# A change to a kernel

A Trainium2 kernel in Tile. Each change is traced through the code before it is run; then its result is given, and at the end why.

## The inputs

From the reference program:

~~~python
D_MODEL = 1024
BATCH = 1
SEQ = 256
DEPTH = 2
CONV_DIM = 512
CONV_WIDTH = 3
NSA_HEADS = 8
NSA_GROUPS = 2
HEADS_PER_GROUP = NSA_HEADS // NSA_GROUPS
HEAD_DIM = 64
ROT_DIM = HEAD_DIM // 4
ROPE_THETA = 500000.0
CMP_BLOCK = 32
CMP_STRIDE = 16
CMP_HIDDEN = 256
SLC_BLOCK = 64
N_SELECT = 16
WINDOW = 512
MEM_LEN = 256
MEM_HEADS = 4
MEM_HEAD_DIM = 128
D_FF = 2816
Q_BLOCK = 128
EPS = 1e-6
NEG = -1e30
BIG = 1e30
SPLIT_SIZES = (CONV_DIM, CONV_DIM, CONV_DIM, NSA_HEADS * HEAD_DIM, 6 * NSA_GROUPS * HEAD_DIM, 3 * NSA_HEADS, MEM_HEADS * MEM_HEAD_DIM, 3 * D_MODEL)
MIX_IN = 3 * CONV_DIM + NSA_HEADS * HEAD_DIM + 6 * NSA_GROUPS * HEAD_DIM + 3 * NSA_HEADS + MEM_HEADS * MEM_HEAD_DIM + 3 * D_MODEL
kernel_name = 'hybrid_conv_nsa_memory_macaron_block'
~~~

The reference program's inputs, by name, type and shape:

~~~text
x: float32 [1, 256, 1024]
mem: float32 [1, 256, 1024]
positions: int32 [1, 256]
ffn1_norm_pre: float32 [2, 1024]
ffn1_norm_post: float32 [2, 1024]
ffn1_w_in: float32 [2, 1024, 5632]
ffn1_w_out: float32 [2, 2816, 1024]
mix_norm_pre: float32 [2, 1024]
mix_norm_post: float32 [2, 1024]
mem_norm: float32 [2, 1024]
w_mix_in: float32 [2, 1024, 6424]
conv_w: float32 [2, 3, 512]
cmp_pos_k: float32 [2, 32, 64]
cmp_pos_v: float32 [2, 32, 64]
cmp_k_w1: float32 [2, 2048, 256]
cmp_k_b1: float32 [2, 256]
cmp_k_w2: float32 [2, 256, 64]
cmp_v_w1: float32 [2, 2048, 256]
cmp_v_b1: float32 [2, 256]
cmp_v_w2: float32 [2, 256, 64]
w_mem_kv: float32 [2, 1024, 1024]
w_branch_conv: float32 [2, 512, 1024]
w_branch_nsa: float32 [2, 512, 1024]
w_branch_mem: float32 [2, 512, 1024]
w_mix_out: float32 [2, 1024, 1024]
ffn2_norm_pre: float32 [2, 1024]
ffn2_norm_post: float32 [2, 1024]
ffn2_w_in: float32 [2, 1024, 5632]
ffn2_w_out: float32 [2, 2816, 1024]
~~~

## The kernel

This version passes the check below. Parts that the changes do not touch are left out, as marked.

~~~python
import math
from contextlib import ExitStack
import concourse.bass as bass
import concourse.tile as tile
from concourse import mybir
from concourse._compat import with_exitstack
from concourse.masks import make_identity
import concourse._compat as _compat
def _warn_once_fixed(msg, *args, **kwargs):
    kwargs.pop("level", None)
    pass
_compat.warn_once_per_call_stack = _warn_once_fixed
# ... lines 13 to 22 left out
OP = mybir.AluOpType
AX = mybir.AxisListType
P = 128
D = 1024
DEPTH = 2
DFF = 2816
EPS = 1e-6
NEG = -1e30
LEAD = 3
AHEAD = 3
LOADS = 7
WBUFS = 8
# ... lines 35 to 50 stand in the diff
def _pieces(value, bits, count):
    out = []
    for _ in range(count):
        e = math.floor(math.log2(abs(value)))
        q = 2.0 ** (e - bits + 1)
        piece = math.floor(value / q) * q
        out.append(piece)
        value -= piece
        if value == 0.0:
            break
    return out
class Nothing:
# ... lines 63 to 66 left out
    def __getitem__(self, key):
# ... lines 68 to 70 left out
def view(ap, off, dims):
    if isinstance(ap, Nothing):
        return ap
    return bass.AP(tensor=ap.tensor, offset=ap.offset + off, ap=[list(ap.ap[0])] + [list(d) for d in dims])
def f32(ap):
    return ap.bitcast(F32)
def trunk_kernel(tc: tile.TileContext, a, out: bass.AP):
    with ExitStack() as ctx:
        def pool(name, bufs, **kw):
            return ctx.enter_context(tc.tile_pool(name=name, bufs=bufs, **kw))
        pools = dict(
            consts=pool("consts", 1), rawp=pool("rawp", RAWBUFS), wp=pool("wp", WBUFS), gp=pool("gp", GBUFS),
            gbp=pool("gbp", GAINS), tp=pool("tp", TBUFS), sp_pool=pool("sp", 2),
# ... lines 84 to 89 left out
def program(nc, pools, a, out, plan):
    dry = plan is None
    consts, rawp, wp, gp, gbp = (pools[k] for k in ("consts", "rawp", "wp", "gp", "gbp"))
    tp, sp_pool, psa, pst = (pools[k] for k in ("tp", "sp_pool", "psa", "pst"))
    class Small:
        @staticmethod
        def tile(shape, dt, name, bufs=None):
            n = 1
            for d in shape[1:]:
                n *= d
            if bufs is not None:
                return sp_pool.tile(shape, dt, name=name, bufs=bufs)
            if n <= 8:
                return sp_pool.tile(shape, dt, name=name, tag="n", bufs=24)
            return sp_pool.tile(shape, dt, name=name, tag="m", bufs=MBUFS)
    sp = Small
    def bank(name):
        return psa.tile([P, 512], F32, name=name, tag="a")
    def tbank():
        return pst.tile([P, 512], F32, name="pt", tag="t")
    def gtile(name, dt=F32):
        return gp.tile([P, 1024], dt, name=name, tag="g")
# ... lines 112 to 117 stand in the diff
    ident = consts.tile([P, P], F32, name="ident")
    if not dry:
        make_identity(nc, ident)
    ident_r = consts.tile([P, P], F32R, name="ident_r")
    nc.vector.tensor_copy(ident_r, ident)
    mhalf = consts.tile([P, 1], F32, name="mhalf")
    nc.gpsimd.memset(mhalf, -0.5)
    phalf = consts.tile([P, 1], F32, name="phalf")
# ... lines 126 to 131 stand in the diff
    loads, splits = [], []
    deferred = []
    serial = [0]
    def ask(kind, key, parts=None):
        if dry:
            if key not in found:
                found[key] = [now[0], kind, key, parts, 0]
                order.append(found[key])
            found[key][4] += 1
            return nc if kind == "g" else [nc, nc]
        if key not in ready:
            fetch(key)
        return ready[key]
    def unit(key, parts):
        hi, lo = ask("w", key, parts)
        later(0, lambda: drop("w", key))
        return hi, lo
    def drop(kind, key):
        if not dry:
            left[key] -= 1
            if left[key] == 0:
                free[kind] += 1
    def gain(name, l, t):
        return ask("g", (name, l, t))
    def load(item):
        _, kind, key, parts, _ = item
        if kind == "g":
            free["g"] -= 1
            g = gbp.tile([P, D], F32, name="gB")
            nc.sync.dma_start(g, a[key[0]][key[1]].partition_broadcast(P))
            ready[key] = g
# ... lines 163 to 188 stand in the diff
        while splits and splits[0][0][0] <= now[0] + AHEAD and free["w"] > 0:
# ... lines 190 to 196 stand in the diff
        for item in list(loads):
            if item[0] > now[0] + LOADS or not any(room.values()):
                break
            kind = "g" if item[1] == "g" else "raw"
            room[kind] = room[kind] and free[kind] > 0
            if room[kind]:
                load(item)
                loads.remove(item)
    def fetch(key):
        while key not in ready:
            if splits and (splits[0][0][2] == key or free["raw"] == 0):
                split_unit()
            else:
                item = loads.pop(0)
                if item[1] == "g" and item[2] != key:
                    raise RuntimeError(f"no room for {key} before {item[2]}")
                load(item)
                if item[1] != "g":
                    continue
    def advance():
        now[0] += 1
        for item in sorted([d for d in deferred if d[0] <= now[0]], key=lambda d: d[:2]):
            deferred.remove(item)
            item[2]()
        prefetch()
    def later(delay, fn):
        serial[0] += 1
        deferred.append((now[0] + delay, serial[0], fn))
    prologue = []
    left = {}
    if not dry:
        loads.extend(plan)
        left.update({item[2]: item[4] for item in plan})
    def mm3(ps, xh, xl, wh, wl, start, stop, skip=False):
# ... lines 231 to 244 stand in the diff
        if scale is None:
            nc.scalar.copy(hi, ps)
            nc.vector.tensor_sub(lo, ps, f32(hi))
        else:
            nc.scalar.activation(hi, ps, AF.Copy, scale=scale)
            nc.vector.scalar_tensor_tensor(lo, ps, scale, f32(hi), op0=OP.mult, op1=OP.subtract)
    def transpose4(src, c0, n=4):
        pt = tbank()
        for j in range(n):
            nc.tensor.transpose(pt[:, j * P:(j + 1) * P], src[:, c0 + j * P:c0 + (j + 1) * P], ident)
        return pt
    def sumsq(halves):
        ss2 = sp.tile([P, 2], F32, name="ss2")
        for i in range(2):
            junk = ttile("junk")
            nc.scalar.activation(junk[:, :512], halves[i], AF.Square, accum_out=ss2[:, i:i + 1])
# ... lines 261 to 263 left out
    def rpow(ss, factor):
        v = sp.tile([P, 1], F32, name="nv")
        k = 1.0 / (D * factor * factor)
        nc.vector.tensor_scalar(v, ss, D * EPS, k, op0=OP.add, op1=OP.mult)
        r = sp.tile([P, 1], F32, name="nr")
        nc.gpsimd.tensor_tensor(r, v, mhalf, op=OP.pow)
        return r
    def transpose_split(h, scale, hi, lo, half):
        pt = transpose4(h, half * 512)
        evac_split(hi[:, half * 512:(half + 1) * 512], lo[:, half * 512:(half + 1) * 512], pt, scale)
# ... lines 274 to 290 stand in the diff
        nc.gpsimd.tensor_copy(rs[:, 0:1], r)
        nc.gpsimd.tensor_tensor(rs[:, 1:2], r, phalf, op=OP.mult)
        nc.gpsimd.tensor_tensor(rs[:, 2:3], rs[:, 1:2], r, op=OP.mult)
        nc.gpsimd.tensor_tensor(rs[:, 3:4], r, peighth, op=OP.mult)
        yield NORM_B
        return tokens_last(hi, lo), [rs[:, i:i + 1] for i in range(4)]
    def postnorm(y, t, key, factor, last=False):
        g = gain(*key)
        ss = sumsq(y)
        tmp = [ttile(f"pn{i}") for i in range(2)]
        for i in range(2):
            sl = slice(i * 512, (i + 1) * 512)
            nc.vector.tensor_tensor(tmp[i][:, :512], y[i], g[:, sl], op=OP.mult)
        drop("g", key)
        r = rpow(ss, factor)
        yield NORM_C
        for i in range(2):
            sl = slice(i * 512, (i + 1) * 512)
            nc.vector.scalar_tensor_tensor(x[t][:, sl], tmp[i][:, :512], r, x[t][:, sl],
                                           op0=OP.mult, op1=OP.add)
            if last:
# ... lines 312 to 318 stand in the diff
            nc.scalar.activation(th[:, :n], pa[:, :n], AF.Tanh, scale=r_half)
            nc.vector.scalar_tensor_tensor(th[:, :n], th[:, :n], 1.0, pa[:, :n], op0=OP.add, op1=OP.mult)
            nc.vector.scalar_tensor_tensor(th[:, :n], th[:, :n], r2_half, pb[:, :n], op0=OP.mult, op1=OP.mult)
            def finish_gate():
                pt = transpose4(th, 0, n // P)
# ... lines 324 to 349 stand in the diff
                    lo[:, i * 512:(i + 1) * 512], k == 0, k == 21)
            yield 0
        yield from postnorm(y, t, (f"ffn{which}_norm_post", l, t), 0.5, which == 2 and l == DEPTH - 1)
    dmask = consts.tile([P, P], F32, name="dmask")
    cmadd = consts.tile([P, 2, 16], F32, name="cmadd")
    cm01 = consts.tile([P, 2, 16], F32, name="cm01")
    bmask = consts.tile([P, 8], F32, name="bmask")
    cosT = consts.tile([P, 2, 8], F32, name="cosT")
    sinT = consts.tile([P, 2, 8], F32, name="sinT")
    smallT = consts.tile([P, 96], F32, name="smallT")
    vz = [consts.tile([P, 1024], F32R, name=f"vz{t}") for t in range(2)]
    def setup():
# ... lines 362 to 378 left out
        posi = consts.tile([P, 2], I32, name="posi")
        nc.gpsimd.dma_start(posi, a["positions"].rearrange("o (t p) -> p (o t)", p=P))
        posf = consts.tile([P, 2], F32, name="posf")
        nc.vector.tensor_copy(posf, posi)
        freq = consts.tile([P, 8], F32, name="freq")
        for j, v in enumerate(INV_FREQ):
            nc.gpsimd.memset(freq[:, j:j + 1], v)
        ang = consts.tile([P, 16], F32, name="ang")
        for t in range(2):
            nc.vector.tensor_scalar(ang[:, t * 8:(t + 1) * 8], freq, posf[:, t:t + 1], None, op0=OP.mult)
        kk = consts.tile([P, 16], F32, name="kk")
        kh = consts.tile([P, 16], F32, name="kh")
        big, big256 = 1.5 * 2.0 ** 23, 1.5 * 2.0 ** 31
        nc.vector.tensor_scalar(kk, ang, 1.0 / (2.0 * math.pi), None, op0=OP.mult)
        nc.vector.tensor_scalar(kk, kk, big, None, op0=OP.add)
        nc.vector.tensor_scalar(kk, kk, -big, None, op0=OP.add)
        nc.vector.tensor_scalar(kh, kk, big256, None, op0=OP.add)
        nc.vector.tensor_scalar(kh, kh, -big256, None, op0=OP.add)
        nc.vector.tensor_sub(kk, kk, kh)
        for c in _pieces(2.0 * math.pi, 8, 5):
            for q in (kh, kk):
                nc.vector.scalar_tensor_tensor(ang, q, -c, ang, op0=OP.mult, op1=OP.add)
# ... lines 401 to 403 left out
        nc.scalar.activation(kk, ang, AF.Sin, scale=0.5)
        nc.vector.tensor_mul(kk, kk, kk)
        nc.vector.tensor_scalar(cosT.rearrange("p t j -> p (t j)"), kk, -2.0, 1.0, op0=OP.mult, op1=OP.add)
        stage = ttile("stage")
# ... lines 408 to 414 left out
        pt = tbank()
        nc.tensor.transpose(pt[:, :96], stage[0:96, 0:P], ident[0:96, 0:96])
        nc.vector.tensor_copy(smallT, pt[:, :96])
    shared = {}
    def begin_layer(l):
        if l == 0:
            setup()
        S = shared[l] = {"ymem": None, "ynsa": [None] * 2, "o": [None] * 2, "parts": [0, 0],
                         "om": [None] * 2, "mparts": 0, "KC": None,
                         "kd": [None] * 2, "gt": [None] * 2, "QT": [None] * 2, "qm": [None] * 2}
        add(("mem", l), memory(l))
    def memory(l):
        S = shared[l]
        H = []
        for mt in range(2):
# ... lines 430 to 447 stand in the diff
        for mt in range(2):
            nc.scalar.activation(ks[mt][:, :512], ps[mt], AF.Copy, scale=H[mt][1][0])
        yield 2
        ps = [bank("acc") for _ in range(2)]
        kh = gtile("kmh", F32R)
        kl = gtile("kml", F32R)
        S["km"] = (kh.rearrange("p (h m) -> p h m", h=4), kl.rearrange("p (h m) -> p h m", h=4))
        for mt in range(2):
            pt = transpose4(ks[mt], 0)
            v = pt.rearrange("p (h m) -> p h m", h=4)
            evac_split(S["km"][0][:, :, mt * P:(mt + 1) * P], S["km"][1][:, :, mt * P:(mt + 1) * P], v)
        yield from products(512)
        S["vm"] = []
        for mt in range(2):
            vm = gtile("vm", F32R)
            evac_split(vm[:, 0:512], vm[:, 512:1024], ps[mt], H[mt][1][0])
            S["vm"].append(vm)
    def rope(src, n, t, write):
        A = sp.tile([P, n, 2, 8], F32, name=f"ra{n}")
        B = sp.tile([P, n, 2, 8], F32, name=f"rb{n}")
        c = view(cosT, t * 8, [[0, n], [0, 2], [1, 8]])
        s = view(sinT, t * 8, [[0, n], [0, 2], [1, 8]])
        nc.gpsimd.tensor_tensor(A, src, c, op=OP.mult)
        nc.gpsimd.tensor_tensor(B, src, s, op=OP.mult)
        write(A, B)
    def kv_first(t, l, ps, r):
        S = shared[l]
        if t == 0:
            S["G"] = [ttile(f"G{i}") for i in range(2)]
            S["KT"] = (gtile("KTh", F32R), gtile("KTl", F32R))
        kvs = ttile("kvs")
        v = kvs[:, 0:384].rearrange("p (x c) -> p x c", x=2)
        src = ps[:, 0:256].rearrange("p (x c) -> p x c", x=2)
        nc.scalar.activation(v[:, :, 0:128], src, AF.Copy, scale=r[0])
        nc.vector.tensor_scalar(v[:, :, 128:192], src[:, :, 0:64], r[0], None, op0=OP.mult)
        kd = ttile("kd")
        S["kd"][t] = kd
        dup_in(kd, 0, ps, 256, r)
        vpad(t, 0, ps, 384, r)
        def turn():
            pt = tbank()
            for i in range(2):
                nc.tensor.transpose(pt[:, i * 256:i * 256 + P], kvs[:, i * 192:i * 192 + 128], ident)
                nc.tensor.transpose(pt[:, i * 256 + P:i * 256 + 2 * P], kvs[:, i * 192 + 64:i * 192 + 192], ident)
            for i in range(2):
                G = S["G"][i]
                for half in range(2):
                    col = t * P + 1 - half
                    pr = slice(64 * half, 64 * half + 64)
                    for g in range(2):
                        which = g if half == 0 else 1 - g
                        eng = nc.scalar.copy if g == 0 else nc.vector.tensor_copy
                        eng(G[pr, g * 260 + col:g * 260 + col + P],
                            pt[pr, i * 256 + which * P:i * 256 + (which + 1) * P])
        later(2, turn)
# ... lines 503 to 505 left out
    def vpad(t, var, ps, c0, r):
        hi = view(vz[t], var * 512, [[192, 2], [1, 64]])
        lo = view(vz[t], var * 512 + 256, [[192, 2], [1, 64]])
        src = view(ps, c0, [[64, 2], [1, 64]])
        evac_split(hi, lo, src, r[0])
    def kv_second(t, l, ps, r):
        S = shared[l]
        kd = S["kd"][t]
        dup_in(kd, 1, ps, 0, r)
        vpad(t, 1, ps, 128, r)
        gt = sp.tile([P, 24], F32, name="gt", bufs=2)
        nc.scalar.activation(gt, ps[:, 256:280], AF.Tanh, scale=r[1])
        nc.vector.tensor_scalar(gt, gt, 0.5, 0.5, op0=OP.mult, op1=OP.add)
        S["gt"][t] = gt
        def write(A, B):
            for half in range(2):
                dst = view(kd, half * 8, [[128, 4], [64, 2], [1, 8]])
                ia = view(A, half * 8, [[16, 4], [0, 2], [1, 8]])
                ib = view(B, (1 - half) * 8, [[16, 4], [0, 2], [1, 8]])
                nc.gpsimd.tensor_tensor(dst, ia, ib, op=OP.add if half else OP.subtract)
        rope(view(kd, 0, [[128, 4], [8, 2], [1, 8]]), 4, t, write)
        def turn():
            pt = transpose4(kd, 0).rearrange("p (v k) -> p v k", v=4)
            kth = S["KT"][0].rearrange("p (v k) -> p v k", v=4)
            ktl = S["KT"][1].rearrange("p (v k) -> p v k", v=4)
            evac_split(kth[:, :, t * P:(t + 1) * P], ktl[:, :, t * P:(t + 1) * P], pt)
        later(3, turn)
    def q_part(t, l, ps, r):
        S = shared[l]
        qs = ttile("qs")
        nc.scalar.activation(qs[:, :512], ps, AF.Copy, scale=r[3])
        q3 = qs[:, :512].rearrange("p (h d) -> p h d", h=8)
        qr = sp.tile([P, 8, 16], F32, name="qr")
        def write(A, B):
            nc.gpsimd.tensor_tensor(qr[:, :, 0:8], A[:, :, 0, :], B[:, :, 1, :], op=OP.subtract)
            nc.gpsimd.tensor_tensor(qr[:, :, 8:16], A[:, :, 1, :], B[:, :, 0, :], op=OP.add)
        rope(view(qs, 0, [[64, 8], [8, 2], [1, 8]]), 8, t, write)
        qe = gtile("qe", F32R)
        QT = [gtile("QT0", F32R), gtile("QT1", F32R)]
        e = qe.rearrange("p (h v d) -> p h v d", h=8, v=2)
        nc.scalar.copy(e[:, :, 0, :], q3)
        nc.vector.tensor_sub(e[:, :, 1, :], q3, f32(e[:, :, 0, :]))
        S["QT"][t] = [q.rearrange("p (h t) -> p h t", h=8) for q in QT]
        def turn(i):
            def go():
                for half in range(2):
                    pt = tbank()
                    for j in range(4):
                        c = half * 4 + j
                        nc.tensor.transpose(pt[:, j * P:(j + 1) * P].bitcast(F32R), qe[:, c * P:(c + 1) * P], ident_r)
                    dst = QT[i][:, half * 512:(half + 1) * 512]
                    if half == 0:
                        nc.scalar.copy(dst, pt)
                    else:
                        nc.vector.tensor_copy(dst, pt)
                if i == 0:
                    nc.scalar.copy(e[:, :, 0, 0:16], qr)
                    nc.vector.tensor_sub(e[:, :, 1, 0:16], qr, f32(e[:, :, 0, 0:16]))
            return go
        later(2, turn(0))
        later(4, turn(1))
# ... lines 567 to 573 left out
    def nsa_attention(t, l, var, g):
        S = shared[l]
        QT = S["QT"][t][1]
        KT = [k.rearrange("p (v k) -> p v k", v=4) for k in S["KT"]]
        gt = S["gt"][t]
        nk = t + 1
# ... lines 580 to 603 left out
        r = recip_gate(sums, 4, view(gt, g * 12 + 1 + var, [[3, 4]]))
        for u in range(nk):
            for i in range(hp):
                c = u * hp + i
                nc.vector.tensor_scalar(pu[u][:, i], pu[u][:, i], r[:, c:c + 1], None, op0=OP.mult)
        yield ATT_C
        for kt in range(nk):
            pt = tbank()
            for c in range(4):
                nc.tensor.transpose(pt[:, c * P:(c + 1) * P], pu[c // hp][:, c % hp, kt * P:(kt + 1) * P], ident)
            ph, pl = ttile("ph", F32R), ttile("pl", F32R)
# ... lines 615 to 618 left out
            accumulate(t, l, 1, [(None, st, mv[:, :512]) for st, mv in ((vh, ph), (vh, pl), (vl, ph))], kt == nk - 1)
    def accumulate(t, l, part, products, last):
        S = shared[l]
        first = S["o"][t] is None
        if first:
            S["o"][t] = bank("o")
        o = S["o"][t]
        if last:
            S["parts"][t] += 1
        closing = last and S["parts"][t] == 5
        for n, (i, st, mv) in enumerate(products):
            dst = o if i is None else o[:, i * P:(i + 1) * P]
            nc.tensor.matmul(dst, lhsT=st, rhs=mv, start=(first and (n == 0)),
                             stop=(closing and n == len(products) - 1), skip_group_check=True)
        if closing:
            y = gtile("ynsa", F32R)
            evac_split(y[:, 0:512], y[:, 512:1024], o)
            S["ynsa"][t] = y
    def compress(l, i):
        S = shared[l]
# ... lines 639 to 643 left out
        F = ttile("F")
        Fv = F[:, :512].rearrange("p (m n) -> p m n", m=16)
        pos = view(smallT, base + 16 * i, [[1, 16], [0, 15]])
        nc.gpsimd.memset(F[:, :512], 0.0)
        for g in range(2):
            nc.vector.tensor_tensor(Fv[:, :, g * 16:g * 16 + 15], view(G, g * 260 + 1, [[2, 16], [16, 15]]), pos,
                                    op=OP.add)
        FHL = gtile("FHL", F32R)
        Fr = FHL.rearrange("p (m v n) -> p m v n", m=16, v=2)
        nc.scalar.copy(Fr[:, :, 0], Fv)
        nc.vector.tensor_sub(Fr[:, :, 1], Fv, f32(Fr[:, :, 0]))
        yield 2
# ... lines 656 to 662 stand in the diff
                nc.tensor.matmul(z[0:64, 0:256], lhsT=FHL[:, m * 64:(m + 1) * 64], rhs=hi[:, c:c + 256],
                                 start=(m == 0), stop=False, skip_group_check=True)
                nc.tensor.matmul(z[0:32, 0:256], lhsT=FHL[:, m * 64:m * 64 + 32], rhs=lo[:, c:c + 256],
                                 start=False, stop=(m == 15), skip_group_check=True)
            yield 1
        zc = ttile("zc")
        nc.scalar.copy(zc[0:64, 0:256], z[0:64, 0:256])
        yield 1
        zt = tbank()
        for ht in range(2):
            nc.tensor.transpose(zt[:, ht * 64:(ht + 1) * 64], zc[0:64, ht * P:(ht + 1) * P], ident[0:64, 0:64])
# ... lines 674 to 678 left out
        nc.vector.tensor_tensor(zs, zs, zv[:, :, 32:64], op=OP.add)
        u1 = sp.tile([P, 2, 32], F32, name="u1")
        nc.vector.tensor_mul(u1, zs, zs)
        nc.vector.tensor_scalar(u1, u1, 0.044715, 1.0, op0=OP.mult, op1=OP.add)
        nc.vector.tensor_mul(u1, u1, zs)
        nc.scalar.activation(u1, u1, AF.Tanh, scale=math.sqrt(2.0 / math.pi))
        nc.vector.tensor_scalar(u1, u1, 0.5, 0.5, op0=OP.mult, op1=OP.add)
        nc.vector.tensor_mul(u1, u1, zs)
        if i == 0:
            w2r = ttile("w2r", F32R)
            wh = w2r[:, 0:256].rearrange("p (k v d) -> p k v d", k=2, v=2)
            wl = w2r[:, 256:512].rearrange("p (k v d) -> p k v d", k=2, v=2)
            src = view(w2s, 0, [[64, 2], [0, 2], [1, 64]])
            nc.scalar.copy(wh, src)
            nc.vector.tensor_sub(wl, src, f32(wh))
            gh = sp.tile([P, 2, 32], F32R, name="gh")
            gl = sp.tile([P, 2, 32], F32R, name="gl")
            nc.scalar.copy(gh, u1)
            nc.vector.tensor_sub(gl, u1, f32(gh))
            yield CMP
            ps = bank("kc")
            for ht in range(2):
                h2, l2 = wh[:, ht].rearrange("p a d -> p (a d)"), wl[:, ht].rearrange("p a d -> p (a d)")
                mm3(ps[:, 0:32], h2, l2, gh[:, ht], gl[:, ht], ht == 0, ht == 1)
# ... lines 703 to 705 left out
        else:
            wh = sp.tile([P, 2, 64], F32R, name="w2vh")
            wl = sp.tile([P, 2, 64], F32R, name="w2vl")
            nc.scalar.copy(wh, w2s)
            nc.vector.tensor_sub(wl, w2s, f32(wh))
            gr = ttile("gr", F32R)
            out_v = gr[:, 0:256].rearrange("p (a i n) -> p a i n", a=4, i=4)
            out_l = gr[:, 256:512].rearrange("p (a i n) -> p a i n", a=4, i=4)
            src = view(u1, 0, [[16, 4], [0, 4], [1, 16]])
            nc.scalar.copy(out_v, src)
# ... lines 716 to 729 left out
            for j, sv in enumerate((f32(vf), vlo)):
                dst = vbd[:, j * 512:(j + 1) * 512].rearrange("p (i g d) -> p i g d", i=4, g=2)
# ... lines 732 to 735 left out
    def cmp_attention(t, l):
        S = shared[l]
        QT = S["QT"][t][0]
# ... lines 739 to 749 left out
        nc.vector.tensor_tensor(sc, sc, view(nm, 0, [[1, 8], [0, 16]]), op=OP.add)
# ... lines 751 to 755 left out
        nc.vector.tensor_tensor(sc, sc, view(r, 0, [[1, 8], [0, 16]]), op=OP.mult)
# ... lines 757 to 768 left out
    def mem_query(t, l, ps, r):
        S = shared[l]
        qs = ttile("qms")
        nc.scalar.activation(qs[:, :512], ps, AF.Copy, scale=r[0])
        def turn():
            pt = transpose4(qs, 0)
            qT = gtile("qmT", F32R)
            evac_split(qT[:, 0:512], qT[:, 512:1024], pt)
            S["qm"][t] = qT
            if t == 1:
                S["ymT"] = [gtile("ymemh", F32R), gtile("ymeml", F32R)]
                for u in range(2):
                    add(("memory", l), mem_attention(l, u))
        later(2, turn)
    def mem_attention(l, u):
        S = shared[l]
        kmh, kml = S["km"]
        scale = 128.0 ** -0.5
# ... lines 787 to 815 left out
        for kt in range(2):
            pt = tbank()
            for i in range(2):
                for t in range(2):
                    c = i * 2 + t
                    nc.tensor.transpose(pt[:, c * P:(c + 1) * P], pm[t][0][:, i, kt * P:(kt + 1) * P], ident)
            ph, pl = ttile("phm", F32R), ttile("plm", F32R)
# ... lines 823 to 825 left out
            for i in range(2):
                h = 2 * u + i
                vh, vl = vm[:, h * P:(h + 1) * P], vm[:, 512 + h * P:512 + (h + 1) * P]
                for n, (st, mv) in enumerate(((vh, ph), (vh, pl), (vl, ph))):
# ... lines 830 to 832 left out
        y = [t[:, u * 512:(u + 1) * 512] for t in S["ymT"]]
        evac_split(y[0], y[1], o)
        S["mparts"] += 1
        if S["mparts"] == 2:
            S["ymem"] = True
    def conv_part(t, l, u_s, c_ps, r):
        S = shared[l]
        v = ttile("v")
        nc.vector.scalar_tensor_tensor(v[:, :512], c_ps, r[0], u_s[:, :512], op0=OP.mult, op1=OP.mult)
        cT = ttile("cT")
        def turn():
            pt = transpose4(v, 0)
            vT = tp.tile([P, 4, 130], F32, name="vT", tag="tmp")
            if t == 0:
                nc.gpsimd.memset(vT[:, :, 0:2], 0.0)
                S["carry"] = sp.tile([P, 4, 2], F32, name="carry", bufs=1)
            else:
                nc.gpsimd.tensor_copy(vT[:, :, 0:2], S["carry"])
            nc.scalar.copy(vT[:, :, 2:130], pt.rearrange("p (c s) -> p c s", c=4))
            if t == 0:
                nc.gpsimd.tensor_copy(S["carry"], vT[:, :, 128:130])
            base = l * 48 + 32
            for c in range(4):
                dst = cT[:, c * P:(c + 1) * P]
                w = [smallT[:, base + 4 * i + c:base + 4 * i + c + 1] for i in range(3)]
                nc.vector.tensor_scalar(dst, vT[:, c, 2:130], w[2], None, op0=OP.mult)
                nc.vector.scalar_tensor_tensor(dst, vT[:, c, 1:129], w[1], dst, op0=OP.mult, op1=OP.add)
                nc.vector.scalar_tensor_tensor(dst, vT[:, c, 0:128], w[0], dst, op0=OP.mult, op1=OP.add)
        later(2, turn)
        return cT
    def conv_out(cT, b_ps, r, put):
        bs = ttile("bs")
        nc.scalar.activation(bs[:, :512], b_ps, AF.Copy, scale=r[0])
        def turn():
            pt = transpose4(bs, 0)
            nc.vector.tensor_tensor(cT[:, :512], cT[:, :512], pt, op=OP.mult)
            y = gtile("yconv", F32R)
            nc.scalar.copy(y[:, 0:512], cT[:, :512])
# ... lines 871 to 885 stand in the diff
    def add(key, task):
        counts[key] = counts.get(key, 0) + 1
        pending.append((key, task))
    def background():
        while pending and len(lanes) < LANES:
            key, task = pending.pop(0)
            lanes.append([now[0], key, task])
        for lane in lanes:
            if lane[0] <= now[0]:
                try:
                    lane[0] = now[0] + next(lane[2])
                except StopIteration:
                    counts[lane[1]] -= 1
                    lanes.remove(lane)
                return True
        return False
    def done(key):
# ... lines 903 to 955 stand in the diff
            transpose_split(merged, 0.5, mh, ml, half)
        mT = tokens_last(mh, ml)
# ... lines 958 to 964 stand in the diff
            yield 0
        yield from postnorm(y, t, ("mix_norm_post", l, t), 1.0)
    def stream(t):
        for l in range(DEPTH):
            yield from ffn(t, l, 1)
            yield from mixer(t, l)
            yield from ffn(t, l, 2)
    streams = [stream(0), stream(1)]
    resume, blocked, steps, live = [0, 0], [None, None], [0, 0], [True, True]
    prefetch()
    while any(live):
        for t in range(2):
            if blocked[t] is not None and blocked[t]():
                blocked[t] = None
        able = [t for t in range(2) if live[t] and blocked[t] is None and resume[t] <= now[0]]
# ... lines 980 to 1001 left out
_INS = ['x', 'mem', 'positions', 'ffn1_norm_pre', 'ffn1_norm_post', 'ffn1_w_in', 'ffn1_w_out',
        'mix_norm_pre', 'mix_norm_post', 'mem_norm', 'w_mix_in', 'conv_w',
        'cmp_pos_k', 'cmp_pos_v', 'cmp_k_w1', 'cmp_k_b1', 'cmp_k_w2', 'cmp_v_w1', 'cmp_v_b1', 'cmp_v_w2',
        'w_mem_kv', 'w_branch_conv', 'w_branch_nsa', 'w_branch_mem', 'w_mix_out',
        'ffn2_norm_pre', 'ffn2_norm_post', 'ffn2_w_in', 'ffn2_w_out']
def kernel(**inputs):
# ... lines 1008 to 1010 left out
    from concourse import mybir as _mybir
    from concourse.bass_utils import run_bass_kernel_spmd as _run
# ... lines 1013 to 1024 left out
~~~

## The check

Each version is built for the chip and then run in the instruction-level simulator with its race detector on. The run must end, and the outputs must be finite and agree with the reference within bounds. A version can fail by a data race, a semaphore race, a deadlock, NaN or inf, wrong values, a read of memory that it has not written, or a refusal by the build. The simulator fills memory that was never written with NaN and refuses most reads of bytes that still belong to an earlier tile. Tile gives a tile its slot at its first write; tiles of one tag take their slots in the order in which the code first writes them, while other ready work may be reordered; a deadlock over slots is found when the kernel is built.

## Change 1, to the kernel above

~~~diff
--- before.py
+++ after.py
@@ -35,16 +35,17 @@
 MBUFS = 7
 ORDER = 0, 2, 1
 ATT_0 = 6
-GAINS = 3
+GAINS = 2
 RAWBUFS = 4
 GBUFS = 19
 TBUFS = 8
 ABUFS = 6
 LANES = 3
-NORM_A, NORM_B, NORM_C = 2, 1, 1
+NORM_B, NORM_C = 1, 1
 SILU = 3
 CMP = 4
 ATT_A, ATT_B, ATT_C, ATT_D = 1, 3, 1, 3
+PRE = ("ffn1_norm_pre", "mix_norm_pre", "ffn2_norm_pre", "mem_norm")
 INV_FREQ = [float.fromhex(v) for v in (
     "0x1.0p+0", "0x1.8d275ep-3", "0x1.341190p-5", "0x1.ddee9cp-8",
     "0x1.72ba44p-10", "0x1.1f91f0p-12", "0x1.be2188p-15", "0x1.5a0f4ep-17")]
@@ -112,6 +113,9 @@
     def ttile(name, dt=F32):
         return tp.tile([P, 520], dt, name=name, tag="tmp")
     x = [consts.tile([P, D], F32, name=f"x{t}") for t in range(2)]
+    gstage = consts.tile([64, P], F32, name="gstage")
+    for i, name in enumerate(PRE):
+        nc.scalar.dma_start(gstage[i * 16:(i + 1) * 16], a[name].rearrange("l (k p) -> (l k) p", p=P))
     for half in range(2):
         sl = slice(half * 512, (half + 1) * 512)
         nc.sync.dma_start(x[0][:, sl], a["x"][0, 0:P, sl])
@@ -126,6 +130,10 @@
     nc.gpsimd.memset(phalf, 0.5)
     peighth = consts.tile([P, 1], F32, name="peighth")
     nc.gpsimd.memset(peighth, 0.125)
+    gT = consts.tile([P, 64], F32, name="gT")
+    gt_ps = tbank()
+    nc.tensor.transpose(gt_ps[:, :64], gstage, ident[0:64, 0:64])
+    nc.vector.tensor_copy(gT, gt_ps[:, :64])
     now = [0]
     order, found, ready = [], {}, {}
     free = {"raw": RAWBUFS, "w": WBUFS, "g": GAINS}
@@ -163,26 +171,48 @@
             return
         free["raw"] -= 1
         raw = rawp.tile([P, 1024], F32, name="raw")
-        width = 0
-        for off, dims, (name, l, k0, nk, c0, n) in parts:
+        segments = []
+        for off, step, name, l, k0, nk, c0, n, gains in parts:
+            dims = [[step, nk], [1, n]] if nk > 1 else [[1, n]]
             if name == "w_branch_nsa":
                 for g in range(2):
                     src = a[name][l, g * 256 + k0 * 64:g * 256 + (k0 + nk) * 64, c0:c0 + n]
-                    nc.sync.dma_start(view(raw[g * 64:(g + 1) * 64], off, dims), src.rearrange("(i d) n -> d i n", d=64))
+                    if nk > 1:
+                        src = src.rearrange("(i d) n -> d i n", d=64)
+                    nc.sync.dma_start(view(raw[g * 64:(g + 1) * 64], off, dims), src)
             else:
                 src = a[name][l, k0 * P:(k0 + nk) * P, c0:c0 + n]
-                nc.sync.dma_start(view(raw, off, dims), src.rearrange("(k p) n -> p k n", p=P))
-            width += dims[0][1] * dims[1][1]
-        splits.append((item, raw, width))
+                if nk > 1:
+                    src = src.rearrange("(k p) n -> p k n", p=P)
+                nc.sync.dma_start(view(raw, off, dims), src)
+            for i in range(nk):
+                segments.append([off + i * step, n, None if gains is None else gain_col(gains, l, k0 + i)])
+        segments.sort(key=lambda v: v[0])
+        merged = []
+        for seg in segments:
+            if merged and merged[-1][2] == seg[2] and merged[-1][0] + merged[-1][1] == seg[0]:
+                merged[-1][1] += seg[1]
+            else:
+                merged.append(seg)
+        splits.append((item, raw, merged))
     def split_unit():
-        item, raw, width = splits.pop(0)
+        item, raw, segments = splits.pop(0)
         free["w"] -= 1
         hi = wp.tile([P, 1024], F32R, name="whi")
         lo = wp.tile([P, 1024], F32R, name="wlo")
-        nc.scalar.copy(hi[:, :width], raw[:, :width])
-        nc.vector.tensor_sub(lo[:, :width], raw[:, :width], f32(hi[:, :width]))
+        for off, n, col in segments:
+            h, w, v = hi[:, off:off + n], lo[:, off:off + n], raw[:, off:off + n]
+            if col is None:
+                nc.scalar.copy(h, v)
+                nc.vector.tensor_sub(w, v, f32(h))
+            else:
+                g = gT[:, col:col + 1]
+                nc.scalar.activation(h, v, AF.Copy, scale=g)
+                nc.vector.scalar_tensor_tensor(w, v, g, f32(h), op0=OP.mult, op1=OP.subtract)
         ready[item[2]] = [hi, lo]
         free["raw"] += 1
+    def gain_col(name, l, k):
+        return PRE.index(name) * 16 + l * 8 + k
     def prefetch():
         if dry:
             return
@@ -190,7 +220,6 @@
             split_unit()
         if now[0] == 0 and not prologue:
             prologue.append(True)
-            load(loads.pop(0))
             load(loads.pop(0))
             nc.sync.dma_start(x[1], a["x"][0, P:2 * P, :])
         room = {"raw": True, "g": True}
@@ -231,14 +260,32 @@
         nc.tensor.matmul(ps, lhsT=xh, rhs=wh, start=start, stop=False, skip_group_check=skip)
         nc.tensor.matmul(ps, lhsT=xh, rhs=wl, start=False, stop=False, skip_group_check=skip)
         nc.tensor.matmul(ps, lhsT=xl, rhs=wh, start=False, stop=stop, skip_group_check=skip)
-    def chunk(hT, name, l, c0, n):
+    def product(hT, name, l, cols, gains):
+        ps = [bank("acc") for _ in cols]
+        joined = len(cols) == 2 and cols[0][0] + cols[0][1] == cols[1][0]
+        for k in range(8):
+            if joined:
+                parts = [(0, 0, name, l, k, 1, cols[0][0], cols[0][1] + cols[1][1], gains)]
+            else:
+                parts = [(i * cols[0][1], 0, name, l, k, 1, c, n, gains) for i, (c, n) in enumerate(cols)]
+            hi, lo = unit((name, l, cols[0][0], k), parts)
+            off = 0
+            for (_, n), p in zip(cols, ps):
+                mm3(p[:, :n], hT[0][:, k], hT[1][:, k], hi[:, off:off + n], lo[:, off:off + n], k == 0, k == 7)
+                off += n
+            yield 0
+        return ps
+    def product2(ps, x2, hi, lo, n, k0, first, last):
+        for kk in range(2):
+            k = k0 + kk
+            mm3(ps[:, :n], x2[0][:, k], x2[1][:, k], hi[:, kk * n:(kk + 1) * n], lo[:, kk * n:(kk + 1) * n],
+                first and kk == 0, last and kk == 1)
+    def halves(hT, name, l, key, parts, gains):
         ps = bank("acc")
         for u in range(4):
-            hi, lo = unit((name, l, c0, u), [(0, [[n, 2], [1, n]], (name, l, 2 * u, 2, c0, n))])
-            for kk in range(2):
-                k = 2 * u + kk
-                mm3(ps[:, :n], hT[0][:, k], hT[1][:, k], hi[:, kk * n:(kk + 1) * n],
-                    lo[:, kk * n:(kk + 1) * n], k == 0, k == 7)
+            hi, lo = unit((name, l, key, u), [(i * n, 512, name, l, 2 * u, 2, c, n, gains)
+                                              for i, (c, n) in enumerate(parts)])
+            product2(ps, hT, hi, lo, 512, 2 * u, u == 0, u == 3)
             yield 0
         return ps
     def evac_split(hi, lo, ps, scale=None):
@@ -274,17 +321,10 @@
     def tokens_last(hi, lo):
         r = "p (k t) -> p k t"
         return hi.rearrange(r, k=8), lo.rearrange(r, k=8)
-    def prenorm(src, key):
-        g = gain(*key)
-        h = gtile("h")
-        for half in range(2):
-            sl = slice(half * 512, (half + 1) * 512)
-            nc.vector.tensor_mul(h[:, sl], src[:, sl], g[:, sl])
-        drop("g", key)
-        yield NORM_A
+    def prenorm(src):
         hi, lo = gtile("hThi", F32R), gtile("hTlo", F32R)
         for half in range(2):
-            transpose_split(h, None, hi, lo, half)
+            transpose_split(src, None, hi, lo, half)
         ss = sumsq([src[:, 0:512], src[:, 512:1024]])
         rs = sp.tile([P, 4], F32, name="rs", bufs=6)
         r = rpow(ss, 1.0)
@@ -312,7 +352,7 @@
                 nc.sync.dma_start(out[0, t * P:(t + 1) * P, sl], x[t][:, sl])
     def ffn(t, l, which):
         w_in, w_out = f"ffn{which}_w_in", f"ffn{which}_w_out"
-        hT, (_, r_half, r2_half, _) = yield from prenorm(x[t], (f"ffn{which}_norm_pre", l, t))
+        hT, (_, r_half, r2_half, _) = yield from prenorm(x[t])
         gT = [None] * 6
         def gate(j, n, pa, pb):
             th = ttile("th")
@@ -324,26 +364,17 @@
                 gT[j] = gtile("gT", F32R)
                 evac_split(gT[j][:, 0:n], gT[j][:, 512:512 + n], pt[:, :n])
             later(SILU, finish_gate)
+        pre = f"ffn{which}_norm_pre"
         for j in range(5):
-            pa = yield from chunk(hT, w_in, l, j * 512, 512)
-            pb = yield from chunk(hT, w_in, l, DFF + j * 512, 512)
+            pa, pb = yield from product(hT, w_in, l, [(j * 512, 512), (DFF + j * 512, 512)], pre)
             gate(j, 512, pa, pb)
-        ps = bank("acc")
-        for u in range(4):
-            hi, lo = unit((w_in, l, "last", u), [
-                (0, [[512, 2], [1, 256]], (w_in, l, 2 * u, 2, 2560, 256)),
-                (256, [[512, 2], [1, 256]], (w_in, l, 2 * u, 2, DFF + 2560, 256))])
-            for kk in range(2):
-                k = 2 * u + kk
-                mm3(ps, hT[0][:, k], hT[1][:, k], hi[:, kk * 512:(kk + 1) * 512],
-                    lo[:, kk * 512:(kk + 1) * 512], k == 0, k == 7)
-            yield 0
+        ps = yield from halves(hT, w_in, l, "last", [(2560, 256), (DFF + 2560, 256)], pre)
         gate(5, 256, ps[:, 0:256], ps[:, 256:512])
         y = [bank("y0"), bank("y1")]
         for k in range(22):
             if k == 12 and t == 0 and which == 1:
                 begin_layer(l)
-            hi, lo = unit((w_out, l, k), [(0, [[1024, 1], [1, 1024]], (w_out, l, k, 1, 0, 1024))])
+            hi, lo = unit((w_out, l, k), [(0, 0, w_out, l, k, 1, 0, 1024, None)])
             gt, c = gT[k // 4], (k % 4) * P
             for i in range(2):
                 mm3(y[i], gt[:, c:c + P], gt[:, 512 + c:512 + c + P], hi[:, i * 512:(i + 1) * 512],
@@ -430,18 +461,14 @@
             m = gtile("m")
             nc.sync.dma_start(m, a["mem"][0, mt * P:(mt + 1) * P, :])
             yield 3
-            H.append((yield from prenorm(m, ("mem_norm", l, mt))))
+            H.append((yield from prenorm(m)))
         yield 6
         ps = [bank("acc") for _ in range(2)]
         def products(c0):
             for u in range(4):
-                hi, lo = unit(("w_mem_kv", l, c0, u), [(0, [[512, 2], [1, 512]], ("w_mem_kv", l, 2 * u, 2, c0, 512))])
+                hi, lo = unit(("w_mem_kv", l, c0, u), [(0, 512, "w_mem_kv", l, 2 * u, 2, c0, 512, "mem_norm")])
                 for mt in range(2):
-                    hT = H[mt][0]
-                    for kk in range(2):
-                        k = 2 * u + kk
-                        mm3(ps[mt], hT[0][:, k], hT[1][:, k], hi[:, kk * 512:(kk + 1) * 512],
-                            lo[:, kk * 512:(kk + 1) * 512], k == 0, k == 7)
+                    product2(ps[mt], H[mt][0], hi, lo, 512, 2 * u, u == 0, u == 3)
                 yield 1
         yield from products(0)
         ks = [ttile("ks") for _ in range(2)]
@@ -656,7 +683,7 @@
         z = bank("z")
         w1 = f"cmp_{nm}_w1"
         for u in range(4):
-            hi, lo = unit((w1, l, u), [(0, [[256, 4], [1, 256]], (w1, l, 4 * u, 4, 0, 256))])
+            hi, lo = unit((w1, l, u), [(0, 256, w1, l, 4 * u, 4, 0, 256, None)])
             for mm in range(4):
                 m = 4 * u + mm
                 c = mm * 256
@@ -871,15 +898,13 @@
             nc.vector.tensor_sub(y[:, 512:1024], cT[:, :512], f32(y[:, 0:512]))
             put(y)
         later(2, turn)
-    def branch(yT, name, l, n0):
-        ps = bank("br")
-        yh, yl = yT
-        for u in range(2):
-            hi, lo = unit((name, l, n0, u), [(0, [[512, 2], [1, 512]], (name, l, 2 * u, 2, n0, 512))])
-            for kk in range(2):
-                k = 2 * u + kk
-                mm3(ps, yh[:, k], yl[:, k],
-                    hi[:, kk * 512:(kk + 1) * 512], lo[:, kk * 512:(kk + 1) * 512], k == 0, k == 3)
+    def branch(yT, name, l):
+        ps = [bank("br") for _ in range(2)]
+        for k in range(4):
+            hi, lo = unit((name, l, k), [(0, 0, name, l, k, 1, 0, 1024, None)])
+            for i in range(2):
+                mm3(ps[i], yT[0][:, k], yT[1][:, k], hi[:, i * 512:(i + 1) * 512], lo[:, i * 512:(i + 1) * 512],
+                    k == 0, k == 3)
             yield 0
         return ps
     pending, lanes, counts = [], [], {}
@@ -903,53 +928,52 @@
         return counts.get(key, 0) == 0
     def mixer(t, l):
         S = shared[l]
-        hT, r = yield from prenorm(x[t], ("mix_norm_pre", l, t))
-        ps = yield from chunk(hT, "w_mix_in", l, 2048, 512)
-        kv_first(t, l, ps, r)
-        ps = yield from chunk(hT, "w_mix_in", l, 2560, 280)
-        kv_second(t, l, ps, r)
+        hT, r = yield from prenorm(x[t])
+        pre = "mix_norm_pre"
+        pa, pb = yield from product(hT, "w_mix_in", l, [(2048, 512), (2560, 280)], pre)
+        kv_first(t, l, pa, r)
+        kv_second(t, l, pb, r)
         if t == 1:
             for i in range(2):
                 add(("cmp", l), compress(l, i))
-        ps = yield from chunk(hT, "w_mix_in", l, 1536, 512)
-        q_part(t, l, ps, r)
+        pa, pb = yield from product(hT, "w_mix_in", l, [(1536, 512), (2840, 512)], pre)
+        q_part(t, l, pa, r)
         def attend():
             for var in range(2):
                 for g in range(2):
                     add(("nsa", l, t), nsa_attention(t, l, var, g))
         later(ATT_0, attend)
-        ps = yield from chunk(hT, "w_mix_in", l, 2840, 512)
-        mem_query(t, l, ps, r)
-        ps = yield from chunk(hT, "w_mix_in", l, 0, 512)
+        mem_query(t, l, pb, r)
+        pa, pb = yield from product(hT, "w_mix_in", l, [(0, 512), (1024, 512)], pre)
         u_s = ttile("us")
-        nc.scalar.activation(u_s[:, :512], ps, AF.Copy, scale=r[0])
-        ps = yield from chunk(hT, "w_mix_in", l, 1024, 512)
-        cT = conv_part(t, l, u_s, ps, r)
-        ps = yield from chunk(hT, "w_mix_in", l, 512, 512)
+        nc.scalar.activation(u_s[:, :512], pa, AF.Copy, scale=r[0])
+        cT = conv_part(t, l, u_s, pb, r)
+        ps = yield from halves(hT, "w_mix_in", l, "bg", [(512, 512)], pre)
         made = []
         conv_out(cT, ps, r, made.append)
         merged = gtile("merged")
         for b in ORDER:
             name = ("w_branch_conv", "w_branch_nsa", "w_branch_mem")[b]
+            pg = yield from product(hT, "w_mix_in", l, [(3352 + b * 1024, 512), (3864 + b * 1024, 512)], pre)
+            th = [ttile("gth") for _ in range(2)]
             for n in range(2):
-                pg = yield from chunk(hT, "w_mix_in", l, 3352 + b * 1024 + n * 512, 512)
-                th = ttile("gth")
-                nc.scalar.activation(th[:, :512], pg, AF.Tanh, scale=r[1])
-                if b == 2:
-                    yield ("until", lambda: S["ymem"] is not None)
-                    yT = [v.rearrange("p (k s) -> p k s", k=4)[:, :, t * P:(t + 1) * P] for v in S["ymT"]]
+                nc.scalar.activation(th[n][:, :512], pg[n], AF.Tanh, scale=r[1])
+            if b == 2:
+                yield ("until", lambda: S["ymem"] is not None)
+                yT = [v.rearrange("p (k s) -> p k s", k=4)[:, :, t * P:(t + 1) * P] for v in S["ymT"]]
+            else:
+                if b == 1:
+                    yield ("until", lambda: S["ynsa"][t] is not None)
+                both = (made[0] if b == 0 else S["ynsa"][t]).rearrange("p (v k s) -> p v k s", v=2, k=4)
+                yT = (both[:, 0], both[:, 1])
+            pb = yield from branch(yT, name, l)
+            for n in range(2):
+                dst = merged[:, n * 512:(n + 1) * 512]
+                if b == ORDER[0]:
+                    nc.vector.scalar_tensor_tensor(dst, th[n][:, :512], 1.0, pb[n], op0=OP.add, op1=OP.mult)
                 else:
-                    if b == 1:
-                        yield ("until", lambda: S["ynsa"][t] is not None)
-                    both = (made[0] if b == 0 else S["ynsa"][t]).rearrange("p (v k s) -> p v k s", v=2, k=4)
-                    yT = (both[:, 0], both[:, 1])
-                pb = yield from branch(yT, name, l, n * 512)
-                dst = merged[:, n * 512:(n + 1) * 512]
-                if b == 0:
-                    nc.vector.scalar_tensor_tensor(dst, th[:, :512], 1.0, pb, op0=OP.add, op1=OP.mult)
-                else:
-                    nc.vector.scalar_tensor_tensor(th[:, :512], th[:, :512], 1.0, pb, op0=OP.add, op1=OP.mult)
-                    nc.vector.tensor_add(dst, dst, th[:, :512])
+                    nc.vector.scalar_tensor_tensor(th[n][:, :512], th[n][:, :512], 1.0, pb[n], op0=OP.add, op1=OP.mult)
+                    nc.vector.tensor_add(dst, dst, th[n][:, :512])
         yield NORM_C
         mh, ml = gtile("mThi", F32R), gtile("mTlo", F32R)
         for half in range(2):
@@ -958,7 +982,7 @@
         yield NORM_B
         y = [bank("y0"), bank("y1")]
         for k in range(8):
-            hi, lo = unit(("w_mix_out", l, k), [(0, [[1024, 1], [1, 1024]], ("w_mix_out", l, k, 1, 0, 1024))])
+            hi, lo = unit(("w_mix_out", l, k), [(0, 0, "w_mix_out", l, k, 1, 0, 1024, None)])
             for i in range(2):
                 mm3(y[i], mT[0][:, k], mT[1][:, k], hi[:, i * 512:(i + 1) * 512],
                     lo[:, i * 512:(i + 1) * 512], k == 0, k == 7)
~~~

### Trace

1. Hunks in order.
 - Constants: `GAINS` 3 to 2, `NORM_A` removed, `PRE` added.
 - Prologue: `gstage` [64, 128], four DMAs; one transpose through a `tbank()` into `gT` [128, 64].
 - `load`/`split_unit`: new part tuples, per-segment scaling by a `gT` column; one fewer load in the prologue.
 - `product`, `product2`, `halves` replace `chunk`; `product` holds two "acc" banks (tag "a").
 - `prenorm`: no gain multiply, no `h` tile, no `NORM_A` wait.
 - `ffn`, `memory`, `compress`: new unit calls.
 - `branch`: two "br" banks, 1024-wide units.
 - `mixer`: column pairs; two `gth` tiles (tag "tmp"); `kv_first` and `kv_second` now called together, likewise `q_part` and `mem_query`.

2. Gain table. `a[name].rearrange("l (k p) -> (l k) p", p=P)` gives 2*8 = 16 rows of 128, at partitions 0, 16, 32, 48. All 64 rows are written before the transpose in program order, and Tile orders the DMAs with it. Output is 128 partitions by 64 fp32 columns, inside one bank. Column `PRE.index(name)*16 + l*8 + k` holds gain[l, k*128+p], which is the weight row on partition p. For `mix_norm_pre`, l=1, k=7 the column is 31, the last of its block. The local `gT = [None] * 6` in `ffn` shadows only inside `ffn`; `split_unit` sees the table.

3. Scaling. `nc.scalar.activation(h, v, AF.Copy, scale=g)` takes a [128,1] scale from SBUF, which the Trainium skill's ScalarE page allows. `scalar_tensor_tensor(w, v, g, f32(h), mult, subtract)` then leaves raw*g - hi. Both tensor inputs and the scalar start at partition 0, so the quadrant hang does not arise. The product (x·g)W equals x(gW), so the algebra holds; the mean square is still taken from `src`.

4. Parts. For (2048,512),(2560,280), 2048+512 = 2560, so the pair is joined: one segment of 792, read as `hi[:, 0:512]` and `hi[:, 512:792]`. For j=0 in `ffn`, 0+512 is not 2816, so two parts sit at 0 and 512 with the same gain column and merge to 1024. "last": segments 0, 512, 256, 768 of 256 sort and merge into (0,512,k) and (512,512,k+1), matching `product2` with n=512. `compress`: step 256, four rows, merged to 1024. `w_branch_nsa`, k=3: rows g*256+192 to g*256+256 on 64 partitions, the old layout. No index fault.

5. Gains. Only `postnorm` asks for them now, one key per stream. Two slots hold the two streams' post gains, and the next pair comes a whole sublayer later. The prologue's single `load(loads.pop(0))` now takes the first weight, since no gain precedes it. Closed.

6. Accumulation flags. Trip k=0 gives start on the first of three matmuls into each bank, k=7 gives stop on the last; the two banks are separate tiles, so no `first_mm` clears the other's bits. `product2` at u=0, kk=0 starts and at u=3, kk=1 stops. Correct.

7. Does `kv_first` moving next to `kv_second` disturb anything deferred? `kv_first` does not write `G` at once; it ends with `later(2, turn)`, and `turn` holds the copies `eng(G[pr, g * 260 + col:...], pt[...])`. `later` stores `now[0] + 2`, and `advance` runs it only when `now[0]` has got there.
 Old order for t=1: `kv_first` at the end of the first chunk, then a four-unit chunk with four `yield 0`, then `kv_second`, then `add(("cmp", l), compress(l, i))`. The turn came due during those four steps, before the add.
 New order: `product` ends; `kv_first(t, l, pa, r)`, `kv_second(t, l, pb, r)` and the `add` run in one generator step with no yield between them. Call the tick T. The turn is due at T+2; compress is queued at T.

8. Can compress start at T or T+1? `background` does `lanes.append([now[0], key, task])` and runs a lane as soon as `lane[0] <= now[0]`; nothing there waits on `deferred`. Its printed body reads `G` in `view(G, g * 260 + 1, [[2, 16], [16, 15]])` before its first printed `yield 2`. Lines 639 to 643 are left out; they precede that read, and names such as `nm`, `base` and `w2s` used later have no other printed definition in compress. A yield there is not shown.

9. Which columns are missing? `col = t*P + 1 - half`. For t=0 the written ranges are 1..128 (half 0) and 0..127 (half 1); for t=1 they are 129..256 and 128..255. The read reaches 1 + 2*15 + 16*14 = 255. So with the t=1 turn still pending, columns from 129 on are read before any instruction writes them. Tile derives dependencies from the order in which instructions are traced; a later write to the same bytes becomes a write after read, so it cannot rescue the read. `G` is `ttile`, a recycled "tmp" slot, so those bytes belong to an earlier tile or were never written.

10. Could another lane hold compress back? Only `memory(l)` is queued earlier. It starts at k=12 of t=0's `w_out` loop, and its yields are 3+1+3+1+6, then four of 1, then 2, then four of 1: about 24 ticks. Stream 0 still needs about ten `w_out` steps, two norm waits and eight product steps, and stream 1 follows behind. If each tick serves one stream step, memory is finished well before T and compress is first in line. If both streams step in a tick, memory may just cover the gap. The choice of stream and the calls to `background` and `advance` are in lines 980 to 1001, left out, so this is likely rather than certain.

11. `mem_query` also moves up beside `q_part`, but its position after sixteen product steps equals the old four chunks, and `memory` itself lost its two `NORM_A` waits. `mem_attention` needs `S["km"]` and `S["vm"]`; the relative timing barely changes.

12. Bank pressure. Each stream now holds two "acc" or "br" banks, four of `ABUFS = 6`; the persistent `o` banks of t=0 and t=1 may add two, and an attention score bank would be a seventh. `gth` is also two per stream among eight "tmp" slots. If an attention tile of tag "tmp" precedes `gth` in first-write order while its score bank waits for `pg` to be read into `gth`, the waits close a cycle. The score tiles are in left-out lines 580 to 603, so this is a possible deadlock only.

13. Weighing. Indices, gains and algebra hold. The first place met that can break is layer 0's compress, reading `G` columns from 129 on before the t=1 turn writes them, since the intervening yields were removed. It depends on the unprinted driver loop, but the printed scheduler has no guard. The bank cycle ranks second. The forecast is a read of unwritten or another tile's bytes, with a fair chance that hidden pacing saves it.

Verdict before the run: it reads memory that it has not written, or goes out of bounds (chance of passing: 36 in 100).

### Result

The version read memory that it had not written, or went out of bounds.

~~~text
RuntimeError: Attempt to read data for sbuf tensor G0_2184 (id: 390) accessed memory that's potentially conflicting with
  - junk_2026 (line 114, 
~~~

## Trying a fix

Steps 7 to 9 found this: `G0_2184` is the `G0` tile read in compress, and `junk_2026`, allocated by `ttile`, is the earlier "tmp" tile whose bytes remain; the message is cut there. Compress must wait two ticks itself, which leaves `add` and its count unchanged.

~~~diff
--- before.py
+++ after.py
@@ -664,4 +664,5 @@
     def compress(l, i):
         S = shared[l]
+        yield 2
         nm = "kv"[i]
         w2s = sp.tile([P, 2, 64], F32, name="w2s")
~~~

A lane started at T or later resumes no earlier than T+2, and `advance` runs the turn when it makes `now[0]` that value, so the copies precede the read. The new risk is that both `G` tiles keep their "tmp" slots slightly longer, and the bank cycle of step 12 is still open. The build of the failing version got as far as a simulated run, which makes a slot deadlock unlikely, though the schedule shifts. Chance of passing: 77 in 100.

The patched version passed the check.

The pass confirms that a wait of two ticks in `compress` lets `turn` be traced before the read; the patched version was not run on a chip. "Compress must wait two ticks itself" is too strong: `mixer` could queue it through `later(2, ...)` (not run). The patch cures the fault and keeps the whole change. It gives up two ticks of a lane, even where `compress` starts late, and relies on `turn`'s delay being at most 2. The try also rests on the left-out driver, lines 980 to 1001, moving `now[0]` only through `advance`.

## Why change 1 failed

The rule: the writes of the bytes that a read takes must be emitted before that read, because a write traced later cannot supply an earlier read.

Before the change the four `yield 0` of the second `chunk` stood between `kv_first` and the add. They kept the order by pacing alone; nothing printed waited for `turn`. A chip would be harmed: it would compute with the earlier tile's leftover bytes (not run).

The trace in hindsight. The deciding steps are 7 to 9: the deferred `turn`, the `compress` queued at T, and the read that reaches past what t=0 wrote.

Step 8 rested on the left-out start of `compress`, and step 10 on the left-out driver. Step 10's "Only `memory(l)` is queued earlier" also assumed that t=0's deferred `attend` had not yet fired. The result settles step 10's doubt: the other lanes did not cover the gap.

Step 12's bank cycle did not arise: the patched version keeps the paired "acc" and "br" banks and the two `gth` tiles, and passes.

To carry over. When a change merges steps of a generator-driven kernel, recount the ticks between each `later(...)` write and the first point where its reader can be emitted, because a removed `yield` can be the only thing that let the write be emitted first.
